# A change to a kernel

A Trainium2 kernel in Tile. Each change is traced through the code before it is run; then its result is given, and at the end why.

## The inputs

From the reference program:

~~~python
D_MODEL = 1024
BATCH = 1
SEQ = 512
DEPTH = 2
GRID_W = 64
CTX_LEN = 256
N_Q_HEADS = 8
N_KV_HEADS = 2
GQA_GROUP = N_Q_HEADS // N_KV_HEADS
HEAD_DIM = 128
ATTN_WIDTH = N_Q_HEADS * HEAD_DIM
KV_WIDTH = N_KV_HEADS * HEAD_DIM
ROPE_THETA = 10000.0
ROPE_FREQS = HEAD_DIM // 4
Q_BLOCK = 128
ATTN_SCALE = 1.0 / math.sqrt(HEAD_DIM)
GMLP_WIDTH = D_MODEL
GMLP_GROUPS = 4
GMLP_GROUP_DIM = GMLP_WIDTH // GMLP_GROUPS
CHUNK = 128
CONV_WIDTH = D_MODEL
CONV_KERNEL = 31
CONV_PAD = CONV_KERNEL // 2
N_BRANCHES = 3
D_FF = 4 * D_MODEL
EPS = 1e-6
Q_OFF = 0
K_OFF = Q_OFF + ATTN_WIDTH
V_OFF = K_OFF + KV_WIDTH
GU_OFF = V_OFF + KV_WIDTH
GV_OFF = GU_OFF + GMLP_WIDTH
CG_OFF = GV_OFF + GMLP_WIDTH
GATE_OFF = CG_OFF + 2 * CONV_WIDTH
IN_COLS = GATE_OFF + N_BRANCHES * D_MODEL
DEPTH_2 = 1
HEAD_DIM_2 = 64
GDN_HEADS = 6
GDN_CONV = 4
GDN_CHUNK = 64
GDN_WIDTH = GDN_HEADS * HEAD_DIM_2
NSA_HEADS = 6
NSA_KV_HEADS = 2
NSA_GROUP = NSA_HEADS // NSA_KV_HEADS
CMP_LEN = 32
WINDOW = 512
def setup_inputs(seed=0):
    out = dict(first_inputs(seed))
    for name, value in second_inputs(seed + 1).items():
        if name != "x":
            out[name + "_2"] = value
    return out
def setup_inputs(seed=0):
    import zlib
    import numpy as np
    out = dict(_drawn_inputs(seed))
    spreads = {}
    factors = {'ctx': 4.208,
     'q_norm_g': 8.0,
     'k_norm_g': 8.0,
     'conv_b': 7.147,
     'conv_norm_b': 8.0,
     'norm_mix_2': 5.479,
     'gdn_norm_2': 8.0,
     'nsa_q_norm_2': 8.0,
     'nsa_k_norm_2': 8.0,
     'cmp_pos_2': 6.276,
     'norm_ffn_2': 4.411}
    for name, (base, spread) in spreads.items():
        noise = np.random.default_rng([zlib.crc32(name.encode()), seed]).standard_normal(out[name].shape)
        drawn = base * np.exp(spread * noise) if base else spread * noise
        out[name] = __import__('jax').numpy.asarray(drawn.astype(out[name].dtype))
    for name, factor in factors.items():
        out[name] = (out[name] * factor).astype(out[name].dtype)
    return out
~~~

## The kernel

This version passes the check below. Parts that the changes do not touch are left out, as marked.

~~~python
import math
from contextlib import ExitStack
import numpy as np
import concourse.bass as bass
import concourse.tile as tile
from concourse import mybir
F32 = mybir.dt.float32
F32R = mybir.dt.float32r
AF = mybir.ActivationFunctionType
ALU = mybir.AluOpType
AX = mybir.AxisListType.X
PSUM = bass.MemoryType.PSUM
DRAM = bass.MemoryType.DRAM
P = 128
D = 1024
KT = 8
S = 512
NCTX = 256
EPS = 1e-6
CW = 256
Q0, K0, V0, GU0, GV0, CG0, CG1, GA0, GG0, GC0 = (
    0, 1024, 1280, 1536, 2560, 3584, 4608, 5632, 6656, 7680)
PC_MIXPRE, PC_MIXPOST, PC_FFPRE, PC_FFPOST, PC_CB, PC_CNG, PC_CNB, PC_GN = range(0, 64, 8)
PC_QN, PC_KN, PC_CONV, PC_ADAB = 64, 65, 66, 314
# ... lines 25 to 28 left out
K2_N = sum(math.prod(w) for _, w in K2)
class FM:
    def __init__(self, b, n, T, dt, name, new=None):
        self.b, self.n, self.T, self.dt, self.name = b, n, T, dt, name
# ... lines 33 to 43 left out
        self.fm, self.c0, self.c1, self.T = fm, c0, c1, c1 - c0
# ... lines 45 to 48 left out
        self.tiles, self.T = tiles, S
# ... lines 50 to 52 left out
NB = {"n": 5, "e": 2, "wr": 4, "wh": 4, "wl": 4, "gl": 3, "sm": 32, "t": 51}
class Parts:
    def __init__(self, b, n, T, dt, name, new=None):
        self.T = T
# ... lines 57 to 61 left out
        self.name, self.T, self.nt, self.ctx = name, T, T // P, ctx
        self.halves = HALVES if T == S else ((0, T),)
def advance(g, n=1):
    for _ in range(n):
# ... lines 66 to 73 left out
class Builder:
    def __init__(self, es, tc, I):
        self.tc, self.nc, self.I = tc, tc.nc, I
# ... lines 77 to 79 left out
        self.cp = ent(tc.tile_pool(name="cp", bufs=1))
        self.wp = ent(tc.tile_pool(name="wp", bufs=2))
        self.sp = ent(tc.tile_pool(name="sp", bufs=4))
        self.tp = ent(tc.tile_pool(name="tp", bufs=NB["t"]))
        self.dp = ent(tc.tile_pool(name="dp", bufs=1, space=DRAM))
# ... lines 85 to 88 left out
    def nm(self, name):
        self.uid += 1
        return f"{name}_{self.uid}"
    def fy(self, name, dt=F32):
        return self.xp.tile([P, S], dt, tag="fy", bufs=self.nfy, name=self.nm(name))
    def t(self, name, dt=F32):
        return self.tp.tile([P, S], dt, tag="t", name=self.nm(name))
    def n(self, name, T=S, dt=F32):
        return self.sp.tile([P, S], dt, tag="n", bufs=NB["n"], name=self.nm(name))[:, 0:T]
    def e(self, name, T=S, dt=F32):
        return self.sp.tile([P, S], dt, tag="e", bufs=NB["e"], name=self.nm(name))[:, 0:T]
    def psum(self, name="g"):
        return self.ps.tile([P, 512], F32, tag="g", bufs=4, name=self.nm(name))
    def psum2(self, name="s"):
        if self.ps_y:
            return self.ps.tile([P, 512], F32, tag="y", bufs=4, name=self.nm(name))
        return self.ps.tile([P, 1024], F32, tag="s2", bufs=2, name=self.nm(name))
    def small(self, n, name="sm"):
        return self.sp.tile([P, 24], F32, tag="sm", bufs=NB["sm"], name=self.nm(name))[:, 0:n]
# ... lines 108 to 122 left out
    def keeping(self, load, passes=2, num=KT):
        kept = {}
        def run(number):
            n = NB["wh"] if number < passes - 1 else 0
# ... lines 127 to 136 left out
    def wload(self, ap, n=KT * P):
        nc = self.nc
        raw = self.wp.tile([P, KT * P], F32, tag="wr", bufs=NB["wr"], name=self.nm("wr"))[:, 0:n]
        nc.sync.dma_start(raw, ap)
        hi = self.wp.tile([P, KT * P], F32R, tag="wh", bufs=NB["wh"], name=self.nm("wh"))[:, 0:n]
        lo = self.wp.tile([P, KT * P], F32R, tag="wl", bufs=NB["wl"], name=self.nm("wl"))[:, 0:n]
        nc.scalar.copy(hi, raw)
        self.wcount += 1
        eng = nc.gpsimd if self.pool_share and self.wcount % self.pool_share == 0 else nc.vector
        eng.tensor_tensor(lo, raw, hi.bitcast(F32), ALU.subtract)
        return hi, lo
    def wload_t(self, ap):
        nc, r = self.nc, []
        raw = self.wp.tile([P, KT * P], F32, tag="wr", bufs=NB["wr"], name=self.nm("wr"))
        nc.sync.dma_start(raw, ap)
        for u in range(2):
            hi, lo = self.t("wth", F32R), self.t("wtl", F32R)
            self.split(raw[:, u * S:(u + 1) * S], hi, lo)
# ... lines 155 to 161 left out
    def gemm(self, ps, W, act, n=P, ks=range(KT), first=0, last=KT - 1):
        for k in ks:
            w = W[k] if len(W) == KT else [w[:, k * n:(k + 1) * n] for w in W]
            self.mm3(ps, w, [x.k(k) for x in act], k == first, k == last)
# ... lines 166 to 177 left out
    def colsum(self, acc, T, ps=None):
# ... lines 179 to 182 left out
    def rsqrt(self, ss, n, scale, post=None, rows=P):
        nc = self.nc
        v = self.small(n)[0:rows]
        nc.vector.tensor_scalar(v, ss, scale, EPS, op0=ALU.mult, op1=ALU.add)
        r = self.small(n)[0:rows]
        nc.gpsimd.tensor_tensor(r, v, self.mhalf[0:rows].to_broadcast([rows, n]), ALU.pow)
        if post is not None:
            r2 = self.small(n)[0:rows]
            nc.vector.tensor_scalar(r2, r, post, None, op0=ALU.mult)
            return r2
        return r
    def bcast(self, col, T, ps=None):
# ... lines 195 to 199 left out
    def add_sq(self, acc, src, k, tile, eng=None):
# ... lines 201 to 203 left out
        else:
            sq = tile("sq", acc.shape[1])
            nc.scalar.activation(sq, src, AF.Square)
            (eng or nc.gpsimd).tensor_tensor(acc, acc, sq, ALU.add)
    def row_scale(self, acc, T):
        return self.rsqrt(self.colsum(acc, T), T // P, 1.0 / D)
    def norm_apply(self, x, T, bc, A, B, hi, lo, ks=range(KT)):
        nc = self.nc
        for k in ks:
# ... lines 213 to 215 left out
            if B is None:
                nc.scalar.activation(hi.k(k), u, AF.Copy, scale=A[:, k:k + 1])
                nc.gpsimd.tensor_scalar(f, u, A[:, k:k + 1], 1.0, op0=ALU.mult, op1=ALU.mult)
            else:
                nc.scalar.activation(hi.k(k), u, AF.Identity, scale=A[:, k:k + 1], bias=B[:, k:k + 1])
                nc.gpsimd.tensor_scalar(f, u, A[:, k:k + 1], B[:, k:k + 1], op0=ALU.mult, op1=ALU.add)
            nc.vector.tensor_tensor(lo.k(k), f, hi.k(k).bitcast(F32), ALU.subtract)
    def new_act(self, T, name, n=KT):
# ... lines 224 to 232 left out
        T = dram.shape[1] // KT
# ... lines 234 to 238 left out
    def store_half(self, x, dram, i):
        T = dram.shape[1] // KT
        dst = dram.rearrange("p (k t) -> p k t", t=T)
        for k, t in x.tiles.items():
            self.nc.sync.dma_start(dst[:, 2 * k:2 * k + 2, i * 256:i * 256 + 256],
# ... lines 244 to 248 left out
        nc, I = self.nc, self.I
        self.mhalf = self.cp.tile([P, 1], F32, name="mhalf")
        nc.vector.memset(self.mhalf, -0.5)
        self.ones = self.cp.tile([P, 1], F32, name="ones")
        nc.vector.memset(self.ones, 1.0)
        self.ident = self.cp.tile([P, P], F32, name="ident")
        nc.sync.dma_start(self.ident, I["ident"])
        self.c2 = self.cp.tile([P, 91], F32, name="c2")
        nc.sync.dma_start(self.c2, I["c2"])
        self.nm2 = self.c2[:, 75:91]
    def setup_layers(self, pool):
        nc, I = self.nc, self.I
        self.lp = pool
        self.cc = pool.tile([P, 2 * KT], F32, name="cc")
        nc.sync.dma_start(self.cc, I["cc"])
        sc = pool.tile([P, 2 * KT], F32, name="scc")
        nc.scalar.activation(sc, self.cc, AF.Silu)
        self.st = pool.tile([P, KT, 32], F32, name="adast")
        nc.vector.memset(self.st, 0.0)
        nc.vector.tensor_copy(self.st[:, :, 0:2], sc.rearrange("p (k v) -> p k v", v=2))
        self.pcol, self.mod, self.wsT, self.bsb = [], [], {}, {}
        for l in range(2):
            pc = pool.tile([P, PC_N], F32, name=f"pcol{l}")
            nc.sync.dma_start(pc, I["pcol"][l])
            self.pcol.append(pc)
            self.mod.append(pool.tile([P, 12, 2, 4], F32, name=f"mod{l}"))
    def setup_rope(self):
        nc, I, pool = self.nc, self.I, self.lp
        self.cos = pool.tile([P, S], F32, name="cos")
        self.sin = pool.tile([P, S], F32, name="sin")
        nc.sync.dma_start(self.cos, I["cos"])
        nc.sync.dma_start(self.sin, I["sin"])
    def setup_gmlp(self, l):
        nc, I, pool = self.nc, self.I, self.xp
        ws = pool.tile([P, 4, P], F32, tag="wsT", bufs=1, name=self.nm("wsT"))
        nc.sync.dma_start(ws, I["gmlp_wsT"][l])
        self.wsT[l] = ws
        bb = pool.tile([P, 4, P], F32, tag="bsb", bufs=1, name=self.nm("bsb"))
        nc.sync.dma_start(bb.rearrange("p a b -> p (a b)"),
                          I["gmlp_bs"][l].rearrange("a b -> (a b)").partition_broadcast(P))
        self.bsb[l] = bb
    def ada_jobs(self, l, c0, c1):
        nc = self.nc
        jobs = []
        v = {}
        def chunk(c, g):
# ... lines 295 to 301 stand in the diff
                    nc.tensor.matmul(v[c][r], self.st[:, 2 * g + u, :], raw[:, (2 * u + h) * CW:(2 * u + h + 1) * CW],
                                     start=(g == 0), stop=(g == 3))
        def row(c):
            r = self.lp.tile([P, CW], F32, tag="adarow", bufs=2, name=self.nm("adarow"))
            nc.vector.tensor_copy(r, v[c])
            v[c] = r
        def end(c):
            ps = self.psum("adat")[:, 0:CW]
            for b in range(2):
                nc.tensor.transpose(ps[:, b * P:(b + 1) * P], v[c][:, b * P:(b + 1) * P], self.ident)
            pv = ps.rearrange("p (b u h x) -> p h b u x", b=2, u=2, h=2)
            pc = self.pcol[l][:, PC_ADAB + 4 * c:PC_ADAB + 4 * c + 4]
            for x in range(2):
                dst = self.mod[l][:, c, x, :]
                for h in range(2):
                    nc.vector.tensor_reduce(dst[:, 2 * h:2 * h + 2], pv[:, h, :, :, x], AX, ALU.add)
                nc.vector.tensor_add(dst, dst, pc)
            del v[c]
        for c in range(c0, c1):
            for g in range(4):
                jobs.append(lambda c=c, g=g: chunk(c, g))
                if g == 1 and c > c0:
# ... lines 324 to 329 stand in the diff
        nc = self.nc
        r = self.lp.tile([P, KT], F32, tag=f"fold{s}_{i}", bufs=2, name=self.nm(name))
        g = self.pcol[l][:, pc:pc + KT].rearrange("p (a b) -> p a b", b=4)
        nc.vector.scalar_tensor_tensor(r.rearrange("p (a b) -> p a b", b=4), self.vec(l, i, s),
                                       1.0 if plus_one else 0.0, g, op0=ALU.add, op1=ALU.mult)
        return r
    def shift(self, l, s, i, name):
        r = self.lp.tile([P, KT], F32, tag=f"shift{s}_{i}", bufs=2, name=self.nm(name))
        self.nc.vector.tensor_copy(r.rearrange("p (a b) -> p a b", b=4), self.vec(l, i, s))
        return r
    def win(self, l, c0):
        return self.wload(self.I["w_in"][l, c0 // P, 0])
    def win_tok(self, l, c0):
        return self.wload_tok(self.I["w_in_t"][l, (c0 - GV0) // CW if c0 >= GV0 else 4])
    def rope(self, ps, T, t0, g):
        nc = self.nc
        a = self.n("ra", T)
        nc.scalar.activation(a, ps, AF.Copy, scale=g)
        r = self.n("rr", T)
        nc.scalar.activation(r[0:64], ps[64:128], AF.Copy, scale=g[64:128])
        nc.scalar.activation(r[64:128], ps[0:64], AF.Copy, scale=g[0:64])
        nc.vector.tensor_mul(a, a, self.cos[:, t0:t0 + T])
        nc.gpsimd.tensor_tensor(r, r, self.sin[:, t0:t0 + T], ALU.mult)
        nc.vector.tensor_add(a, a, r)
        return a
    def kv(self, st, l, h, c0, c1):
        nc, T = self.nc, c1 - c0
        hv = [Cols(x, c0, c1) for x in h]
        g = self.pcol[l][:, PC_KN:PC_KN + 1]
        K, V = self.new_act(T, "k" + st.name, 2), self.new_act(256, "v" + st.name, T // P)
        pend = []
        for m in range(2):
            ps = self.psum("k")[:, :T]
            self.gemm(ps, self.win(l, K0 + m * P), hv)
            sq = self.n("ksq", T)
            nc.scalar.activation(sq, ps, AF.Square)
            if st.ctx:
                a = self.n("ka", T)
                nc.scalar.activation(a, ps, AF.Copy, scale=g)
            else:
                a = self.rope(ps, T, c0, g)
            pend.append((a, sq))
            self.tick()
        W = self.win_tok(l, V0)
        for j in range(T // P):
# ... lines 375 to 377 left out
            if j == 0:
                ss = [self.colsum(sq, T) for _, sq in pend]
# ... lines 380 to 386 left out
    def attention(self, st, l, h, kvs, fill=()):
        nc, T, nqp = self.nc, st.T, st.nt // 2
        g = self.pcol[l][:, PC_QN:PC_QN + 1]
# ... lines 390 to 394 left out
        def project(hd, part):
            if part == 0:
# ... lines 397 to 415 left out
        def scores(hd, qp):
            q, rq = qs[hd]
            Ps = []
            for qt in (2 * qp, 2 * qp + 1):
# ... lines 420 to 423 left out
                mx = self.small(1)
                nc.vector.tensor_reduce(mx, s[:, :W], AX, ALU.max)
                nb = self.small(1)
                nc.vector.tensor_scalar(nb, mx, rq[:, qt:qt + 1], -1.0, op0=ALU.mult, op1=ALU.mult)
                p = self.xp.tile([P, 768], F32, tag="p", bufs=4, name=self.nm("p"))
                sm = self.small(1)
                nc.scalar.activation(p[:, :W], s[:, :W], AF.Exp, bias=nb, scale=rq[:, qt:qt + 1], accum_out=sm)
                rc = self.small(1)
                nc.vector.reciprocal(rc, sm)
                nc.gpsimd.tensor_scalar(p[:, :W], p[:, :W], rc, 1.0, op0=ALU.mult, op1=ALU.mult)
                Ps.append(p)
            work[hd, qp] = Ps
        def turn(hd, qp):
            Ps = work[hd, qp]
            PT = []
            for kp in range(nk // 2):
# ... lines 440 to 446 left out
                PT.append(pt)
# ... lines 448 to 461 left out
        for t in range(first, n + lv):
            if 0 <= t < n:
                scores(*units[t])
            hd, part = divmod(t + 2 * nqp, nqp)
            if nqp == 2:
                if 0 <= hd < 8:
                    project(hd, part)
                if part == 0 and 0 <= hd - 1 < 8:
# ... lines 470 to 488 left out
    def branch(self, st, l, h, act, wname, gate0, merged, ahead, out=None):
        nc, T = self.nc, st.T
# ... lines 491 to 499 left out
        for k in range(KT):
# ... lines 501 to 504 left out
            else:
                nc.vector.tensor_mul(sg.k(k), pb, sg.k(k))
                nc.gpsimd.tensor_tensor(merged.k(k), merged.k(k), sg.k(k), ALU.add)
# ... lines 508 to 512 left out
    def gmlp(self, st, l, h):
        nc, T = self.nc, st.T
        gv = [[self.t("gv") for _ in range(2)] for _ in range(st.nt)]
        ss = [self.small(4) for _ in range(st.nt)]
        for c in range(4):
            W = self.win_tok(l, GV0 + c * CW)
            for j in range(st.nt):
# ... lines 520 to 522 left out
                dst = gv[j][c // 2][:, o:o + CW]
                nc.scalar.activation(dst, ps, AF.Gelu_apprx_tanh)
                junk = self.e("junk", CW)
                nc.scalar.activation(junk, dst, AF.Square, accum_out=ss[j][:, c:c + 1])
                self.tick(0.5)
        for j in range(st.nt):
            s1 = self.small(1)
            nc.vector.tensor_reduce(s1, ss[j], AX, ALU.add)
            rs = self.rsqrt(s1, 1, 1.0 / D)
            for x in range(2):
                nc.gpsimd.tensor_scalar(gv[j][x], gv[j][x], rs, 1.0, op0=ALU.mult, op1=ALU.mult)
        act = self.new_act(T, "g")
        pend = None
        def finish(k, u):
# ... lines 537 to 542 left out
            nc.vector.scalar_tensor_tensor(v.rearrange("p (a b) -> p a b", b=P),
                                           sv.rearrange("p (a b) -> p a b", b=P),
                                           self.pcol[l][:, PC_GN + k:PC_GN + k + 1], bs,
                                           op0=ALU.mult, op1=ALU.add)
            nc.gpsimd.tensor_tensor(u, u, v, ALU.mult)
# ... lines 548 to 559 left out
    def conv_jobs(self, st, l, h, Y):
        nc, T = self.nc, st.T
        pc = self.pcol[l]
        jobs = []
        for k in range(KT):
            gls = []
            def proj(k=k, gls=gls):
                gl = self.xp.tile([P, S + 30], F32, tag="gl", bufs=NB["gl"], name=self.nm("gl"))
# ... lines 568 to 576 left out
                gls.append(gl)
            jobs.append(proj)
            for j in range(31):
                def tap(k=k, j=j, gls=gls):
                    w = pc[:, PC_CONV + j * KT + k:PC_CONV + j * KT + k + 1]
                    src = gls[0][:, j:j + T]
                    if j == 0:
                        nc.vector.tensor_scalar(Y.k(k), src, w, pc[:, PC_CB + k:PC_CB + k + 1],
                                                op0=ALU.mult, op1=ALU.add)
                    else:
                        nc.vector.scalar_tensor_tensor(Y.k(k), src, w, Y.k(k), op0=ALU.mult, op1=ALU.add)
                jobs.append(tap)
        order = [jobs[0], jobs[32]]
        for k in range(KT):
            order += jobs[32 * k + 1:32 * k + 32]
            if k + 2 < KT:
                order.append(jobs[32 * (k + 2)])
        return order
    def conv_act_jobs(self, st, l, Y, act):
        nc, T = self.nc, st.T
        pc = self.pcol[l]
# ... lines 598 to 604 left out
        def center():
            mu = self.small(st.nt)
            nc.vector.tensor_scalar(mu, self.colsum(v["ss"], T), 1.0 / D, None, op0=ALU.mult)
# ... lines 608 to 619 left out
        def apply(k):
            nc.vector.tensor_mul(Y.k(k), Y.k(k), v["bc"])
            nc.scalar.activation(Y.k(k), Y.k(k), AF.Silu, scale=pc[:, PC_CNG + k:PC_CNG + k + 1],
# ... lines 623 to 630 left out
    def acc(self, T, name="acc"):
        return self.sp.tile([P, 256], F32, tag="acc", bufs=4, name=self.nm(name))[:, 0:T]
# ... lines 633 to 639 left out
    def chain_jobs(self, y, T, acc, G, x, A, B, hv, done=None):
# ... lines 641 to 644 left out
        def b():
            bc = self.bcast(v["r"], T)
            v["acc"] = self.acc(T, "xacc")
            for k in range(KT):
                u = self.n("ru", T)
                nc.vector.tensor_mul(u, y.k(k), bc)
                nc.vector.scalar_tensor_tensor(x.k(k), u, G[:, k:k + 1], x.k(k), op0=ALU.mult, op1=ALU.add)
# ... lines 652 to 660 left out
    def spread(self, jobs, units):
        self.flush_bg()
        self.bg = list(jobs)
        self.bg_rate = len(self.bg) / units + 1e-6 if units else 1.0
    def mixer(self, st, l, h, kvs, early=(), jobs=lambda: ()):
        nc, T = self.nc, st.T
        with self.tc.tile_pool(name=f"mx{st.name}{l}", bufs=1) as self.xp:
# ... lines 668 to 689 left out
        def rest():
            self.spread(jobs(), 7.0 if st.ctx else None)
# ... lines 692 to 695 left out
    def ff(self, sts, hs, w1, w2, pre, tail, after, jobs=()):
# ... lines 697 to 707 left out
        def up(k, W, si, c0, c1):
# ... lines 709 to 715 left out
            for (hi, a, b), _ in parts:
                o = slice(a, b) if q < 3 else slice(0, 256)
                nc.scalar.activation(hi.k(k)[:, o], r[:, a - c0:b - c0], AF.Square)
            nc.gpsimd.tensor_tensor(r, r, r, ALU.mult)
            for (hi, a, b), (lo, _, _) in parts:
                o = slice(a, b) if q < 3 else slice(0, 256)
                nc.vector.tensor_tensor(lo.k(k)[:, o], r[:, a - c0:b - c0], hi.k(k)[:, o].bitcast(F32), ALU.subtract)
        def down(q, hid, k, W, si, c0, c1, acc=None, first=False):
# ... lines 724 to 728 left out
            else:
                self.gemm(ps, W, [seg(x) for x in hid[si]], ks=range(KT)[::-1], first=KT - 1, last=0)
# ... lines 731 to 741 left out
        for n, (c0, c1) in enumerate(HALVES):
# ... lines 743 to 748 left out
            if n == 0:
                self.spread(jobs, 45.0)
        def last(passes):
# ... lines 752 to 758 left out
        for q in range(4):
            for si in [list(range(len(sts)))] if q < 3 else [[s] for s in range(len(sts))][::-1]:
# ... lines 761 to 765 left out
                if q == 3 and si != [0]:
                    last([(si[0], 0, sts[si[0]].T)])
# ... lines 768 to 776 left out
        last([(0, *c) for c in HALVES])
# ... lines 778 to 780 left out
    def first_block(self):
        nc, I = self.nc, self.I
# ... lines 783 to 785 left out
        jobs = self.ada_jobs(0, 0, 4)
        for j in jobs[:-1]:
            j()
        ci = self.load_x(I["ctxT"], NCTX, "ci")
        rs = {}
        def stats(s, x, T):
            acc = self.n("acc", T)
            for k in range(KT):
                self.add_sq(acc, x.k(k), k, self.n, nc.vector)
            r = self.row_scale(acc, T)
            rs[s] = self.lp.tile([P, T // P], F32, name=f"rs{s}")
            nc.vector.tensor_copy(rs[s], r)
        stats(1, ci, NCTX)
        jobs[-1]()
        self.setup_rope()
        h, kvs = {}, []
        for l in range(2):
            last = l == 1
            A = [self.fold(l, s, 1, PC_MIXPRE, True, "A") for s in range(2)]
            B = [self.shift(l, s, 0, "B") for s in range(2)]
            if not last:
                h[1] = self.new_act(NCTX, "hc")
                self.norm_apply(ci, NCTX, self.bcast(rs[1], NCTX), A[1], B[1], *h[1])
                del ci
                kvc = self.kv(sc, l, h[1], 0, NCTX)
                self.pool_share = 2
                xs = {}
                def more():
                    xs["x"] = self.load_x(I["xT"], S, "xi")
                    return [lambda: stats(0, xs["x"], S)]
                mg = self.mixer(sc, l, h[1], [kvc], jobs=more)
                xi = xs.pop("x")
                self.pool_share = 0
                h[0] = self.new_act(S, "hx")
                self.spread(self.norm_jobs(xi, S, rs[0], A[0], B[0], h[0]), 7.0)
                y = FM(self, KT, NCTX, F32, "yc")
                self.run_bg()
                for k in range(KT):
                    ps = self.psum("woc")[:, :NCTX]
                    self.gemm(ps, self.wload(I["w_out"][l, k, 0]), mg)
                    nc.scalar.copy(y.k(k), ps)
                    self.tick()
                self.flush_bg()
                self.store_x(y, dram["yc"])
                del xi, y
                kvs = [self.kv(sx, l, h[0], *c) for c in HALVES] + [kvc]
# ... lines 832 to 841 stand in the diff
                acc = self.acc(NCTX, "cacc")
                for k in range(KT):
                    self.add_sq(acc, y.k(k), k, self.n)
                h2.append(self.new_act(NCTX, "hc2"))
                sts.append(sc)
                return self.chain_jobs(y, NCTX, lambda: acc, late["G1"][1], x, late["A2"][1], late["B2"][1],
                                       h2[0], lambda: self.store_x(x, dram["c1"]))
            mg = self.mixer(sx, l, h[0], kvs, self.ada_jobs(0, 4, 12) if not last else (), context)
            G1, A2, B2, G2 = (late[n] for n in ("G1", "A2", "B2", "G2"))
            h2.insert(0, self.new_act(S, "hx2"))
            src, dst = (I["xT"] if l == 0 else dram["x2"]), dram[f"x{2 * l + 1}"]
            pre = []
            load = self.keeping(lambda k: self.wload(I["w_out"][l, k, 0]))
            for i, (c0, c1) in enumerate(HALVES):
                x, y = FM(self, KT, 256, F32, f"xm{i}"), FM(self, KT, 256, F32, f"yx{i}")
                self.load_half(x, src, i)
                acc = self.acc(256, "wacc")
                for n, (k, W) in enumerate(load(i)):
                    ps = self.psum("wo")[:, :256]
                    self.gemm(ps, W, [Cols(m, c0, c1) for m in mg])
                    nc.scalar.copy(y.k(k), ps)
                    self.add_sq(acc, y.k(k), n, self.e)
                    self.tick()
                pre = self.chain_jobs(y, 256, lambda acc=acc: acc, G1[0], x, A2[0], B2[0],
                                      [Cols(z, c0, c1) for z in h2[0]],
                                      lambda x=x, i=i: self.store_half(x, dst, i))
                if i == 0:
                    self.spread(pre, None)
            del x, y, mg
            h, kvs, xn = {}, {}, {}
            def tail(si, c0, c1, y, acc):
                T = c1 - c0
                s, i = sts[si].ctx, c0 // 256
                x = FM(self, KT, 256, F32, f"xn{s}{i}")
                if s:
                    self.load_half(x, dram["c1"], 0)
                else:
                    self.load_half(x, dram[f"x{2 * l + 1}"], i)
                if s not in h:
                    h[s] = self.new_act(sts[si].T, "hb" if last else "hn")
                hv = [Cols(z, c0, c1) for z in h[s]]
                if last:
                    return self.chain_jobs(y, T, acc, G2[s], x, self.nm2, None, hv,
                                           lambda: self.store_half(x, dram["x4"], i))
                An, Bn = self.fold(1, s, 1, PC_MIXPRE, True, "A"), self.shift(1, s, 0, "B")
                return self.chain_jobs(y, T, acc, G2[s], x, An, Bn, hv,
                                       None if s else lambda: self.store_half(x, dram["x2"], i))
            def after():
                if last:
                    self.project_pre(h[0])
                    return
                for key, st, c in (("c", sc, (0, NCTX)), (0, sx, HALVES[0]), (1, sx, HALVES[1])):
                    if key == 1:
                        self.flush_bg()
# ... lines 896 to 902 stand in the diff
        return h[0], dram["x4"]
    def setup2(self):
        nc, I, pool = self.nc, self.I, self.bp
        c = {}
        k2 = pool.tile([P, K2_N], F32, name="k2")
        nc.sync.dma_start(k2, I["k2"])
        o = 0
        for n, w in K2:
            v = k2[:, o:o + math.prod(w)]
            c[n] = v.rearrange("p (a b) -> p a b", a=w[0]) if len(w) == 2 else v
            o += math.prod(w)
        c["c2"] = self.c2
        self.c = c
        new = lambda n, w, k=4: pool.tile([P, k, w], F32, name=n)
        self.kq = [[pool.tile([P, 2, 256], F32, name=f"kq{p}{u}") for u in range(2)] for p in range(3)]
        self.us = new("us", 384)
        self.ksx = pool.tile([P, 32 + S], F32, name="ksx")
        self.vcm = pool.tile([P, P], F32, name="vcm")
        self.beta, self.gates, self.gc = new("beta", 6), new("gates", 18), new("gcs", 6)
        self.eg, self.ekd, self.glb = new("eg", 6), new("ekd", 6), new("glb", 3, 8)
        self.rq = new("rq", 6)
        self.ones2 = pool.tile([P, 2], F32, name="ones2")
        nc.vector.memset(self.ones2, 0.0)
        for x in range(2):
            nc.vector.memset(self.ones2[x * 64:x * 64 + 64, x:x + 1], 1.0)
        self.rqn = [pool.tile([P, 16], F32, name=f"rqn{t}") for t in range(3)]
        self.zs, self.qz, self.pm, self.X2 = {}, {}, [None] * 2, [None] * 2
        nel = pool.tile([P, 6], F32, name="nel")
        nc.scalar.activation(nel, c["a_log"], AF.Exp)
        nc.vector.tensor_scalar(nel, nel, -1.0, None, op0=ALU.mult)
        self.nel = nel
    def kqv(self, p, t0, n):
        return self.kq[p][t0 // 256][:, :, t0 % 256:t0 % 256 + n]
    def conv2(self, ps, i):
        nc = self.nc
        col = lambda j: self.c2[:, j * 9 + i:j * 9 + i + 1]
        y, raw = self.t("gy"), self.n("graw")
        nc.scalar.copy(raw, ps)
        nc.scalar.activation(y, ps, AF.Copy, scale=col(3))
        for d in range(1, 4):
            nc.vector.scalar_tensor_tensor(y[:, d:], raw[:, 0:S - d], col(3 - d), y[:, d:], op0=ALU.mult, op1=ALU.add)
        if i < 3:
            for u in range(2):
                nc.scalar.activation(self.kq[i][u][:, 1, :], y[:, u * 256:u * 256 + 256], AF.Silu)
        else:
            nc.scalar.activation(y, y, AF.Silu)
            self.kvf[i - 3] = y
    def cmp_in(self, ps, i):
        self.X2[i] = self.t("x2").rearrange("p (h m) -> p h m", h=2)
        for hd in range(2):
            for par in range(2):
                dst = self.X2[i][par * 64:par * 64 + 64, hd, :]
                src = ps[hd * 64:hd * 64 + 64].rearrange("p (m e) -> p e m", e=2)[:, par, :]
                if hd == 0:
                    self.nc.scalar.copy(dst, src)
                else:
                    self.nc.vector.tensor_copy(dst, src)
    def nsa_q(self, ps, t):
# ... lines 961 to 964 left out
        z = [self.t("qz") for _ in range(2)]
# ... lines 966 to 970 left out
    def nsa_q_stats(self, t):
# ... lines 972 to 977 left out
        nc.vector.tensor_scalar(self.rqn[t][:, 8:16], self.rqn[t][:, 0:8], -1.0, None, op0=ALU.mult)
    def pool_in(self, ps, i):
# ... lines 980 to 982 left out
        for sh, a in ((1, 0), (2, 0), (4, 0), (8, 64)) if i else ((1, 0), (2, 64)):
# ... lines 984 to 987 left out
            nc.gpsimd.tensor_tensor(nx[a:, sh:], cur[a:, sh:], cur[a:, 0:S - sh], ALU.add)
# ... lines 989 to 994 left out
    def z_in(self, ps, i):
        self.zs[i] = self.t("z")
        self.nc.scalar.activation(self.zs[i], ps, AF.Silu)
    def small_cols(self, tv):
        nc, c = self.nc, self.c
        new = lambda n: self.small(24, n).rearrange("p (j c) -> p j c", c=6)
# ... lines 1001 to 1006 left out
        nc.vector.tensor_scalar(e, x, -1.0, None, op0=ALU.mult)
        nc.vector.tensor_tensor(e, e, x, ALU.min)
        nc.scalar.activation(e, e, AF.Exp)
        nc.vector.tensor_scalar(u, e, 1.0, None, op0=ALU.add)
        nc.scalar.activation(l, u, AF.Ln)
        nc.vector.tensor_mul(l, l, e)
        nc.vector.tensor_scalar(u, u, -1.0, 2.0 ** -23, op0=ALU.add, op1=ALU.max)
        nc.vector.reciprocal(u, u)
        nc.vector.tensor_mul(l, l, u)
        nc.vector.scalar_tensor_tensor(g, x, 0.0, l, op0=ALU.max, op1=ALU.add)
# ... lines 1017 to 1025 left out
    def small_cols_last(self):
# ... lines 1027 to 1034 left out
        for par in range(2):
            src = ps3[:, 24 * (par + 1):24 * (par + 2)].rearrange("p (j q x) -> p j q x", q=3, x=2)
            dst = self.glb.rearrange("p (j e) q -> p j e q", e=2)
            for x in range(2):
                nc.scalar.activation(dst[x * 64:x * 64 + 64, :, par, :], src[x * 64:x * 64 + 64, :, :, x], AF.Exp)
    def project_pre(self, h):
        I = self.I
# ... lines 1042 to 1059 left out
    def project_first(self, h):
        I = self.I
# ... lines 1062 to 1071 left out
        nc, I = self.nc, self.I
# ... lines 1073 to 1095 left out
    def k_tok(self, h):
# ... lines 1097 to 1101 left out
        for j in range(4):
# ... lines 1103 to 1107 left out
            ss = self.small(4)
            nc.vector.tensor_reduce(ss, h64(sq), AX, ALU.add)
# ... lines 1110 to 1129 left out
    def compress(self, i):
# ... lines 1131 to 1134 left out
        xg = [self.t("xg")[:, 0:496].rearrange("p (e h n) -> p e h n", h=2, n=31) for _ in range(2)]
# ... lines 1136 to 1143 left out
        for u in range(2):
            for v in range(2):
                raw = self.wp.tile([P, KT * P], F32, tag="wr", bufs=NB["wr"], name=self.nm("cw1"))
                nc.sync.dma_start(raw, self.I["cmp_w1"][i, u, v])
                rv = raw.rearrange("p (k n) -> p k n", n=CW)
# ... lines 1149 to 1153 left out
        nc.scalar.activation(hid, ph, AF.Silu)
# ... lines 1155 to 1172 left out
        ss = self.small(2)[0:31]
        nc.vector.tensor_reduce(ss, h64(sq), AX, ALU.add)
# ... lines 1175 to 1181 left out
    def gdn_prep(self):
# ... lines 1183 to 1187 left out
        self.vt, self.kh, self.U, self.QK = ({} for _ in range(4))
        kz, dec, bs, eg = {}, {}, {}, {}
        def rows(p):
            tps = {}
            for what in "kqv":
# ... lines 1193 to 1203 left out
                ss = self.small(8)
                nc.vector.tensor_reduce(ss, h64(sq), AX, ALU.add)
# ... lines 1206 to 1212 left out
        def feats(p):
# ... lines 1214 to 1218 left out
            kz[p] = [self.t("kz") for _ in range(2)]
# ... lines 1220 to 1240 left out
            nc.gpsimd.tensor_tensor(jh(d), jh(d), two(self.beta, p), ALU.mult)
            nc.gpsimd.tensor_tensor(h64(bs[p]), h64(d), m8(c["strict"]), ALU.mult)
        def inner(p):
# ... lines 1244 to 1253 left out
            for u in range(2):
                kq = self.kq[p][u]
                nc.gpsimd.tensor_tensor(kq[:, 0, :], kq[:, 1, :], eg[p][:, u * 256:u * 256 + 256], ALU.mult)
# ... lines 1257 to 1268 left out
    def gdn_inverse(self):
# ... lines 1270 to 1275 left out
        def masked(g, lv, name, eng):
# ... lines 1277 to 1279 left out
            eng.tensor_tensor(e2(uo), u, m, ALU.mult)
# ... lines 1281 to 1288 left out
        def transpose(g):
            tp = self.psum("dt")
            for x in range(4):
                nc.tensor.transpose(tp[:, x * P:(x + 1) * P], E[g][:, x * P:(x + 1) * P], self.ident)
            Dm[g] = self.t("D")
            nc.scalar.copy(Dm[g], tp)
# ... lines 1295 to 1307 left out
        def solve(p):
            kg = self.t("kg")
            nc.gpsimd.tensor_tensor(jh(kg), jh(self.kh[p]), two(self.eg, p), ALU.mult)
            self.kd[p] = self.t("kd")
            nc.gpsimd.tensor_tensor(jh(self.kd[p]), jh(self.kh[p]), two(self.ekd, p), ALU.mult)
# ... lines 1313 to 1361 left out
    def gdn_scan(self):
# ... lines 1363 to 1367 left out
        vz = [self.t("vz")[:, 0:384] for _ in range(4)]
        for t in vz:
            nc.gpsimd.memset(t, 0.0)
        state = lambda: self.bp.tile([P, 384], F32, tag="S", bufs=3, name=self.nm("S"))
        St = state()
        nc.gpsimd.memset(St, 0.0)
        oT, late = {}, {}
        def out1(j, po):
# ... lines 1376 to 1379 left out
            ss = self.small(6)
            nc.vector.tensor_reduce(ss, h64(sq), AX, ALU.add)
            ro = self.rsqrt(ss, 6, 1.0 / 64)
            nc.vector.tensor_mul(h64(o), h64(o), bc(ro))
        for j in range(4):
            po = self.psum("o")
            for par in range(2):
# ... lines 1387 to 1389 left out
                if i < 7:
                    Sn = state()
                    nc.gpsimd.tensor_tensor(pp(Sn), pp(St), self.glb[:, i, :].unsqueeze(2).to_broadcast([P, 3, P]),
                                            ALU.mult)
# ... lines 1394 to 1418 left out
        for p in range(3):
# ... lines 1420 to 1423 left out
            nc.vector.scalar_tensor_tensor(z, tp, c["c2"][:, 40:41], z, op0=ALU.mult, op1=ALU.mult)
# ... lines 1425 to 1430 left out
    def nsa(self):
# ... lines 1432 to 1435 left out
        wide = lambda tag, n: self.wp.tile([P, KT * P], F32, tag=tag, bufs=NB[tag], name=self.nm(n))
        pr, pt, cmp3 = {}, {}, {}
        def scores(n, i):
# ... lines 1439 to 1445 left out
            if i == 0:
                pr[n] = [wide("wr", "psel"), wide("wr", "pwin"), self.t("pmid")]
# ... lines 1448 to 1468 left out
            if i == 0:
                todo.append((3, s[:, 288:320], self.rqn[t][:, 6 + x:7 + x], self.rqn[t][:, 14 + x:15 + x]))
# ... lines 1471 to 1473 left out
        def soft(sd, r, nr, gate):
            m = len(sd)
            mx, nb, sm, cf = (self.small(m) for _ in range(4))
            for b, (s, d) in enumerate(sd):
                nc.vector.tensor_reduce(mx[:, b:b + 1], s, AX, ALU.max)
            nc.vector.tensor_scalar(nb, mx, -1e25, nr, op0=ALU.max, op1=ALU.mult)
# ... lines 1480 to 1484 left out
            for b, (s, d) in enumerate(sd):
                nc.gpsimd.tensor_scalar(d, d, cf[:, b:b + 1], 1.0, op0=ALU.mult, op1=ALU.mult)
# ... lines 1487 to 1492 left out
        def turn(n, gs):
            x = n % 2
            if gs[0] == 0:
                pt[n] = [wide("wh" if x == 0 else "wl", "npt") for _ in range(3)]
            for gi in gs:
# ... lines 1498 to 1507 left out
                dst = pt[n][gi // 2][:, (gi % 2) * 512:(gi % 2) * 512 + 512]
                if gi % 2:
                    nc.scalar.copy(dst, tp)
                else:
                    nc.vector.tensor_copy(dst, tp)
# ... lines 1513 to 1569 left out
    def second_block(self, h, xin, out):
        nc, I = self.nc, self.I
# ... lines 1572 to 1574 left out
        with self.tc.tile_pool(name="bp", bufs=1) as self.bp:
# ... lines 1576 to 1584 left out
        for i, (c0, c1) in enumerate(HALVES):
# ... lines 1586 to 1588 left out
            for n, (k, W) in enumerate(load(i)):
                ps = self.psum("wo2")[:, :256]
                self.gemm(ps, W, [Cols(m, c0, c1) for m in y], ks=[3, 4, 5, 6, 7, 0, 1, 2], first=3, last=2)
# ... lines 1592 to 1614 left out
        with self.tc.tile_pool(name="ff2", bufs=1) as self.xp:
            self.ff([sx], [h2], lambda n: I["w_ff1_2"][n, 0], lambda n, q: I["w_ff2_2"][n, q], pre, tail,
                    lambda: None)
def build(tc, I, out):
    with ExitStack() as es:
        b = Builder(es, tc, I)
        b.setup()
        with tc.tile_pool(name="lp", bufs=1) as lp:
            b.ps_y = False
            with tc.tile_pool(name="ps", bufs=4, space=PSUM) as b.ps:
                b.setup_layers(lp)
                h, xd = b.first_block()
        b.ps_y = True
        with tc.tile_pool(name="ps2", bufs=4, space=PSUM) as b.ps:
            b.second_block(h, xd, out)
def _chunks(w):
    *lead, K, N = w.shape
    n = len(lead)
    w = w.reshape(*lead, K // D, KT, P, N // P, P)
    ax = list(range(n)) + [n + 3, n, n + 2, n + 1, n + 4]
    return np.ascontiguousarray(w.transpose(ax)).reshape(*lead, N // P, K // D, P, KT * P)
def _chunks_tok(w):
    *lead, K, N = w.shape
    n = len(lead)
    w = w.reshape(*lead, 2, 4, P, N // CW, CW)
    ax = list(range(n)) + [n + 3, n, n + 2, n + 1, n + 4]
    return np.ascontiguousarray(w.transpose(ax)).reshape(*lead, N // CW, 2, P, KT * P)
def _cols(v):
    v = np.asarray(v)
    return np.swapaxes(v.reshape(*v.shape[:-1], v.shape[-1] // P, P), -1, -2)
def _fm(x):
    T, N = x.shape
    return np.ascontiguousarray(x.T.reshape(N // P, P, T).transpose(1, 0, 2)).reshape(P, -1)
def _rope_tables():
    f = np.float32
    row = np.repeat(np.arange(S // 64), 64).astype(f)
    col = np.tile(np.arange(64), S // 64).astype(f)
    inv = (f(10000.0) ** (-np.arange(32, dtype=f) / f(32))).astype(f)
    ang = np.concatenate([row[:, None] * inv, col[:, None] * inv], axis=-1).astype(f)
    c, s = np.cos(ang).T.astype(f), np.sin(ang).T.astype(f)
    return np.concatenate([c, c], 0), np.concatenate([-s, s], 0)
def layout(i):
    i = {k: np.asarray(v) for k, v in i.items()}
    o = {}
# ... lines 1659 to 1665 stand in the diff
        o[n] = _chunks(i[n])
    L = 2
    o["pcol"] = np.concatenate(
        [_cols(i[n]) for n in ("mix_pre_g", "mix_post_g", "ffn_pre_g", "ffn_post_g", "conv_b", "conv_norm_g",
                               "conv_norm_b", "gmlp_norm_g")]
        + [i["q_norm_g"][:, :, None], i["k_norm_g"][:, :, None],
           _cols(i["conv_w"]).transpose(0, 2, 1, 3).reshape(L, P, 31 * KT), _cols(i["ada_b"])], -1)
    o["gmlp_wsT"] = i["gmlp_ws"].transpose(0, 3, 1, 2)
    o["gmlp_bs"] = i["gmlp_bs"]
    o["cos"], o["sin"] = _rope_tables()
    o["ident"] = np.eye(P, dtype=np.float32)
    f32 = np.float32
    w = i["w_in_2"][0]
    qkv, z, ba, q, kv, gate, u = np.split(w, [1152, 1536, 1548, 1932, 2700, 2718], axis=1)
    q = np.concatenate([q[:, h * 64:h * 64 + 64] for t in range(3) for h in (t, 3 + t)], 1)
    kc, vc, ks, vs, kw, vw = np.split(kv, 6, axis=1)
    big = np.concatenate([qkv, kc, vc, q, u, z], 1)
    o["w_in2"] = _chunks(big)[:, 0]
    wk = np.concatenate([ks, kw, ba, gate], 1).reshape(KT, P, CW + 30).transpose(1, 0, 2)
    o["w_in2k"] = np.zeros((3, P, 3, CW + 30), f32)
    for u in range(3):
        o["w_in2k"][u, :, :min(3, KT - 3 * u)] = wk[:, 3 * u:3 * u + 3]
    o["w_in2k"] = o["w_in2k"].reshape(3, P, -1)
    o["w_in2t"] = _chunks_tok(np.concatenate([vs, vw], 1))[0]
    dup = lambda v: np.concatenate([v, v], -1)[..., None]
    o["c2"] = np.concatenate(
        [_cols(i["conv_w_2"][0]).transpose(1, 0, 2).reshape(P, 36), dup(i["nsa_q_norm_2"][0]),
         dup(i["nsa_k_norm_2"][0, 1]), dup(i["nsa_k_norm_2"][0, 2]), dup(i["nsa_k_norm_2"][0, 0]),
         dup(i["gdn_norm_2"][0]), _cols(i["cmp_pos_2"][0, 0].reshape(-1)), _cols(i["cmp_pos_2"][0, 1].reshape(-1)),
         _cols(i["pool_scale_2"][0]), _cols(i["norm_mix_2"][0]), _cols(i["norm_ffn_2"][0])], 1)
    o["cmp_w1"] = i["cmp_w1_2"][0].reshape(2, 2, 2, 4, P, CW).transpose(0, 1, 2, 4, 3, 5).reshape(2, 2, 2, P, KT * P)
    pw = np.zeros((P, 2, P), f32)
    for g in range(4):
        a = (g % 2) * 64
        pw[a:a + 64, g // 2, a:a + 64] = i["pool_w_2"][0, g]
    wo = i["w_out_2"][0]
    rows = ([np.arange(384)] + [384 + h * 64 + np.arange(64) for t in range(3) for h in (t, 3 + t)]
            + [np.arange(768, 1024)])
    o["w_out2"] = _chunks(wo[np.concatenate(rows)])
    o["w_ff1_2"], o["w_ff2_2"] = _chunks(i["w_ffn1_2"][0]), _chunks(i["w_ffn2_2"][0])
    k = {}
    a = np.arange(P)
    same = (a[:, None] // 64) == (a[None] // 64)
    k["tri"] = (same & (a[:, None] <= a[None])).astype(f32)
    k["sellast"] = (same & (a[:, None] % 64 == 63)).astype(f32)
# ... lines 1711 to 1716 left out
    for b in (1, 2, 4, 8, 16, 32):
        lv.append((a[:, None] // (2 * b) == a[None] // (2 * b)) & (a[:, None] // b % 2 == 0) & (a[None] // b % 2 == 1))
    k["lvl"] = np.stack(lv, 1).astype(f32)
    k["trim"] = np.where(a[None] <= a[:, None], 0.0, -1e30).astype(f32)
    pos = np.arange(S).reshape(4, P)
# ... lines 1722 to 1724 left out
    k["cmpw2"] = i["cmp_w2_2"][0].reshape(2, 2, P, 64).transpose(2, 0, 1, 3)
    k["poolw"] = pw
    k["a_log"], k["dt_bias"] = (np.broadcast_to(i[n][0], (P, 6)) for n in ("a_log_2", "dt_bias_2"))
    o["k2"] = np.concatenate([k[n].reshape(P, -1) for n, _ in K2], 1)
# ... lines 1729 to 1733 left out
def kernel(**inputs):
# ... lines 1735 to 1746 left out
    return np.ascontiguousarray(got.reshape(P, KT, S).transpose(2, 1, 0)).reshape(1, S, D)
~~~

## The check

Each version is built for the chip and then run in the instruction-level simulator with its race detector on. The run must end, and the outputs must be finite and agree with the reference within bounds. A version can fail by a data race, a semaphore race, a deadlock, NaN or inf, wrong values, a read of memory that it has not written, or a refusal by the build. The simulator fills memory that was never written with NaN and refuses most reads of bytes that still belong to an earlier tile. Tile gives a tile its slot at its first write; tiles of one tag take their slots in the order in which the code first writes them, while other ready work may be reordered; a deadlock over slots is found when the kernel is built. The race detector takes semaphore waits and drains, with what follows from them, as order. Queue order serves between TensorE's matmuls and transposes, except in the row-tile case below; on another engine it does not order a compute instruction's write after an earlier compute instruction's read, whatever the distance. It also counts as data races, when nothing orders them, two engines on one PSUM bank and 32-partition quadrant, reads included; two matmuls from different row tiles of one tiling mode into one bank and quadrant; and two Pool instructions in which different Q7 cores both read or both write the same 16 partitions, the cores being counted from each operand's start partition. A wait on an engine's compute instruction covers its earlier compute instructions. Most reads of SBUF or PSUM bytes last written under another tensor's name are refused, padding included.

## Change 1, to the kernel above

~~~diff
--- before.py
+++ after.py
@@ -295,7 +295,7 @@
             if g == 0:
                 v[c] = self.psum("ada")[:, 0:CW]
             raw = self.wp.tile([P, KT * P], F32, tag="wr", bufs=NB["wr"], name=self.nm("wr"))
-            nc.sync.dma_start(raw, self.I["ada_w"][l, c, g])
+            nc.sync.dma_start(raw, self.I["ada_w"][c, g])
             for u in range(2):
                 for h in range(2):
                     r = slice(64 * u + 32 * h, 64 * u + 32 * h + 32)
@@ -324,6 +324,30 @@
                     jobs.append(lambda c=c: end(c - 1))
             jobs.append(lambda c=c: row(c))
         return jobs + [lambda: None, lambda: end(c1 - 1)]
+    def ada_dot_jobs(self, l):
+        nc = self.nc
+        row = []
+        def cond(x):
+            row[:] = [self.t("crow") for _ in range(2)]
+            for u in range(2):
+                nc.sync.dma_start(row[u], self.I["crow"][x, u].partition_broadcast(P))
+                nc.scalar.activation(row[u], row[u], AF.Silu)
+        def dot(x, c):
+            raw = self.wp.tile([P, KT * P], F32, tag="wr", bufs=NB["wr"], name=self.nm("wr"))
+            nc.sync.dma_start(raw, self.I["ada_wt"][c])
+            part = self.small(1)
+            acc = self.pcol[l][:, PC_ADAB + c:PC_ADAB + c + 1]
+            for u in range(2):
+                junk = self.e("junk")
+                dst = part if u == 0 else self.mod[l][:, c // 4, x, c % 4:c % 4 + 1]
+                nc.vector.tensor_tensor_reduce(junk, raw[:, u * S:(u + 1) * S], row[u], 1.0, acc,
+                                               ALU.mult, ALU.add, dst)
+                acc = part
+        jobs = []
+        for x, n in ((1, 16), (0, 48)):
+            jobs.append(lambda x=x: cond(x))
+            jobs += [lambda x=x, c=c: dot(x, c) for c in range(n)]
+        return jobs + [row.clear]
     def vec(self, l, i, s):
         return self.mod[l][:, 2 * i:2 * i + 2, s, :]
     def fold(self, l, s, i, pc, plus_one, name):
@@ -832,10 +856,10 @@
             late = {}
             h2, sts = [], [sx]
             def context():
-                late["G1"] = [self.fold(l, s, 2, PC_MIXPOST, False, "G1") for s in range(2)]
-                late["A2"] = [self.fold(l, s, 4, PC_FFPRE, True, "A2") for s in range(2)]
-                late["B2"] = [self.shift(l, s, 3, "B2") for s in range(2)]
-                late["G2"] = [self.fold(l, s, 5, PC_FFPOST, False, "G2") for s in range(2)]
+                late["G1"] = [self.fold(l, s, 2, PC_MIXPOST, False, "G1") for s in range(2 - last)]
+                late["A2"] = [self.fold(l, s, 4, PC_FFPRE, True, "A2") for s in range(2 - last)]
+                late["B2"] = [self.shift(l, s, 3, "B2") for s in range(2 - last)]
+                late["G2"] = [self.fold(l, s, 5, PC_FFPOST, False, "G2") for s in range(2 - last)]
                 if last:
                     return ()
                 y, x = self.load_x(dram["yc"], NCTX, "yc"), self.load_x(I["ctxT"], NCTX, "xc")
@@ -896,7 +920,7 @@
                     kvs[key] = self.kv(st, 1, h[st.ctx], *c)
             with self.tc.tile_pool(name=f"ff{l}", bufs=1) as self.xp:
                 self.ff(sts, h2, lambda n: I["w_ff1"][l, n, 0], lambda n, q: I["w_ff2"][l, n, q], pre, tail, after,
-                        self.ada_jobs(1, 0, 12) if not last else ())
+                        self.ada_dot_jobs(1) if not last else ())
             del h2
             if not last:
                 kvs = [kvs[0], kvs[1], kvs["c"]]
@@ -1659,7 +1683,9 @@
     o["xT"] = _fm(i["x"][0])
     o["ctxT"] = _fm(i["ctx"][0])
     o["cc"] = np.stack([_cols(i["c"][0]), _cols(i["c_ctx"])], -1).reshape(P, 2 * KT)
-    o["ada_w"] = i["ada_w"].reshape(2, 4, 2, P, 12, 512).transpose(0, 4, 1, 3, 2, 5).reshape(2, 12, 4, P, KT * P)
+    o["ada_w"] = i["ada_w"][0].reshape(4, 2, P, 12, 512).transpose(3, 0, 2, 1, 4).reshape(12, 4, P, KT * P)
+    o["ada_wt"] = i["ada_w"][1].T.reshape(48, P, D)
+    o["crow"] = np.stack([i["c"][0], i["c_ctx"]]).reshape(2, 2, S)
     w = i["w_in"]
     o["w_in_t"] = _chunks_tok(np.concatenate([w[..., GV0:CG0], w[..., V0:GU0]], -1))
     for n in ("w_in", "w_attn_o", "w_gmlp_o", "w_conv_o", "w_out", "w_ff1", "w_ff2"):
~~~

### Trace

1. The hunks in order.
   - `ada_jobs.chunk`: the DMA source becomes `self.I["ada_w"][c, g]`, with no layer index. Tag "wr" is unchanged.
   - New `ada_dot_jobs(l)`: two "t" tiles `crow`, one "wr" tile per `dot`, one "sm" `part`, "e" junk tiles, and writes to `self.mod[l]`. It reads `pcol[l]`. No PSUM.
   - `context()`: four folds/shifts run over `range(2 - last)`.
   - The ff call gets `self.ada_dot_jobs(1)` in place of `self.ada_jobs(1, 0, 12)`.
   - `layout`: `ada_w` keeps layer 0 only; `ada_wt` and `crow` are new.

2. Does the layer-less `ada_w` keep its bytes? Old: reshape (2,4,2,P,12,512), transpose (0,4,1,3,2,5), giving [l][c][g][p][u][512]. New: layer 0 as (4,2,P,12,512), transpose (3,0,2,1,4), giving [c][g][p][u][512]. These are the same for l = 0. The remaining callers of `ada_jobs` are `ada_jobs(0, 0, 4)` and `ada_jobs(0, 4, 12)`, both layer 0. A slice `[c, g]` is [128, 1024], the shape of `raw`. Closed.

3. Which column does `mod[l][:, c, x, j]` hold in the old code? The chunk has 512 columns. Column half h takes 256, and `end` splits each half into blocks b of 128, writing `dst[:, 2 * h:2 * h + 2]` over b. So j = 2h+b and partition p hold output column 512c + 128j + p. In the new code `ada_w[1].T` is (6144, 1024), reshaped (48, 128, 1024), so `ada_wt[c][p]` is output column 128c + p. Its destination is `[:, c // 4, x, c % 4]`. For c = 0: chunk 0, j 0. For c = 22: chunk 5, j 2, column 2816 = 512*5 + 256. For c = 47: chunk 11, j 3, column 6016. All agree. The bias `PC_ADAB + c` matches the old `PC_ADAB + 4 * c + j`.

4. Are the contraction and the condition order right? `crow` is stacked c, c_ctx, as `cc` was, so x = 0 is c and x = 1 the context; `s=1` is the context in `fold`. Each is (2, 512), and `crow[x, u]` covers d in 512u..512u+511, as `raw[:, u * S:(u + 1) * S]` does. `partition_broadcast(P)` makes it [128, 512], the size of a "t" tile. Silu is applied in place on the tile, as the old path applied Silu to `cc`.

5. Follow one `dot`. At u = 0 the seed `acc` is the bias column, the destination `part`, and then `acc = part`. At u = 1 the seed is `part` and the destination the `mod` column. The sum is bias + first half + second half. `part` is written before it is read. The Trainium skill warns that a [P,1] statistic used as the next DVE op's scalar is read stale without a wait. Here both accesses go through one declared tile `part`, so Tile records the dependency and puts in the semaphore. Operands are fp32 SBUF tensors at partition 0, with unequal-quadrant inputs absent. Whether the positional argument order fits `tensor_tensor_reduce` is not shown; out, two inputs, scale, seed, two ops and accumulator is a consistent form.

6. Do the reused buffers hold? "wr" is written by DMA and read by two DVE ops. "e" has 2 slots: junk is written and never read, so each slot is free when its op is done. "sm" has 32 slots, and `part` dies at the end of `dot`. A new writer on a slot waits for the old tile's release. Closed.

7. Can the `crow` tiles exhaust tag "t" (51 slots)? The first `cond` takes two. The second builds two more, but the old pair's last reads are traced before the first DMA writes the new one, and a slot is taken at first write; so no more than two are needed at once. In ff with `sts` = [sx, sc], `h2` as hi/lo is 16 tiles for S = 512. If a 256-wide activation packs two k per tile, as `store_half` indexes, the context adds 8: 24 in all. A `hid` set of the same form is another 24. That is 48, and 50 with `crow`, within 51. The half-wide x and y of the last chain hold 8 more until their jobs run, but `self.spread(jobs, 45.0)` begins with `self.flush_bg()`, so those are traced before the first `cond`. The allocations of `hid` and the accumulators are left out, so this sum is not complete. The second pair is released when the last `dot` has read it. No cycle follows from the printed lines.

8. Is every `mod[1]` column written before it is read? x = 1 gets c 0..15, chunks 0..3; x = 0 gets c 0..47, chunks 0..11. `vec` reads chunks 2i and 2i+1. In the layer-0 tail, `fold(1, s, 1, ...)` reads 2, 3 and `shift(1, s, 0, ...)` reads 0, 1, for both s; the l = 1 loop head does the same. `context()` at l = 1 reads i = 2, 4, 3, 5, i.e. chunks 4..11. For s = 1 these are now unwritten, which would be NaN. `2 - last` is 2 - True = 1, so only s = 0 is folded. Later uses are `G1[0]`, `A2[0]`, `B2[0]` and `G2[s]` with `s = sts[si].ctx`; at l = 1 `sts` stays [sx] because `context` returns early. No s = 1 index remains.

9. Is the trace order also right, given that jobs run from ticks? There are 1 + 16 + 1 + 48 + 1 = 67 jobs over 45 units, about 1.49 per unit. The context tail at q = 3 needs the first 17 jobs, about 12 units; the s = 0 tail needs 34, about 23 units. Quarters 0 to 2 come before the first `last` call, with eight k up and eight k down each, so the count is passed unless ticks are much rarer than the 45 suggests. The remaining columns are read only in the l = 1 `context`, after `after()` has called `flush_bg()`. Closed as far as printed.

10. Do removed lines take a wait with them? The layer-1 `ada_jobs` used PSUM tag "g" and `adarow`; their semaphores were generated by Tile from the accesses, and it generates them anew for the changed code, so no other access loses a wait. Layer 0 still uses `st`, `ident` and `adarow`.

11. Weighing: no fault is certain. The riskiest access is the unwritten s = 1 half of `mod[1]` for chunks 4..11, closed by `range(2 - last)`. Next is the "t" count, about 50 of 51 on partly unseen lines, where a shortage would be a slot deadlock at the build. The sums remain fp32 with a different order, a small difference. The forecast is a pass.

Verdict before the run: it passes the check (chance of passing: 76 in 100).

### Result

The version passed the check. It also gave the right result on a Trainium2 chip.

## Why change 1 passed

A near version read memory that it had not written, or went out of bounds:

~~~text
RuntimeError: Attempt to read data for sbuf tensor mod1_95 (id: 16) accessed memory that's uninitialized
~~~

From that version to this one:

~~~diff
--- before.py
+++ after.py
@@ -857,8 +857,8 @@
             h2, sts = [], [sx]
             def context():
-                late["G1"] = [self.fold(l, s, 2, PC_MIXPOST, False, "G1") for s in range(2)]
-                late["A2"] = [self.fold(l, s, 4, PC_FFPRE, True, "A2") for s in range(2)]
-                late["B2"] = [self.shift(l, s, 3, "B2") for s in range(2)]
-                late["G2"] = [self.fold(l, s, 5, PC_FFPOST, False, "G2") for s in range(2)]
+                late["G1"] = [self.fold(l, s, 2, PC_MIXPOST, False, "G1") for s in range(2 - last)]
+                late["A2"] = [self.fold(l, s, 4, PC_FFPRE, True, "A2") for s in range(2 - last)]
+                late["B2"] = [self.shift(l, s, 3, "B2") for s in range(2 - last)]
+                late["G2"] = [self.fold(l, s, 5, PC_FFPOST, False, "G2") for s in range(2 - last)]
                 if last:
                     return ()
~~~

The change stops writing part of `self.mod[1]`. In `ada_dot_jobs`, `for x, n in ((1, 16), (0, 48))` fills 48 columns for x = 0 (chunks 0 to 11) but only 16 for x = 1, which is chunks 0 to 3. The old `ada_jobs(1, 0, 12)` wrote both halves of all twelve chunks.

`vec` reads chunks 2i and 2i+1. The layer-0 tail and the head of layer 1 use i = 0 and i = 1 for both s, so chunks 0 to 3 suffice there. `context()` at l = 1 uses i = 2, 4, 3 and 5, chunks 4 to 11. For s = 1 nobody writes those.

`range(2 - last)` keeps it right: with `last` True only s = 0 is folded. Afterwards only `G1[0]`, `A2[0]`, `B2[0]` and `G2[s]` are indexed, and `sts` stays `[sx]` because `context` returns first.

The near version differs in these four lines alone. Its message names tensor `mod1_95` and uninitialized memory; the first such read is likely the s = 1 fold with i = 2, chunks 4 and 5. The deciding rule, that memory never written may as a rule not be read, comes from the check and the message.

The trace in hindsight. The forecast was right. Step 8 decided it: it set the written chunks (0 to 3 for x = 1) against the reads of chunks 4 to 11 and named `range(2 - last)`; the near version's message confirms that cause. The column map of step 3 (2816 = 5·512 + 256, 6016 = 47·128) and the 67 jobs of step 9 recount correctly.

Step 7's 50 of 51 tiles rested on left-out allocations and a guessed packing; the pass settles that no slot deadlock arises, not the count. Step 5 left the argument order of `tensor_tensor_reduce` open; the correct result settles it. Step 9 relied on tick sites partly left out, and the pass shows the columns arrive in time.

To carry over. When a change stops computing part of a buffer for one case, list the index ranges still written for that case and compare them with every later read, including folds whose results are never used.
